# A change to a kernel

A Trainium2 kernel in raw Bass. Each change is traced through the code before it is run; then its result is given, and at the end why.

## The inputs

From the reference program:

~~~python
D_MODEL = 1024
BATCH = 1
SEQ = 1024
DEPTH = 2
DEC_BATCH = 8
DEC_SEQ = 8
PAST_LEN = 8192
PAGE_SIZE = 128
GLA_HEADS = 4
GLA_DK = 32
GLA_DV = 64
GLA_WIDTH = GLA_HEADS * GLA_DV
GLA_LOWRANK = 16
GLA_GATE_TAU = 16.0
GLA_CHUNK = 32
LRU_WIDTH = 256
LRU_BLOCKS = 4
LRU_BLOCK_W = LRU_WIDTH // LRU_BLOCKS
CONV_WIDTH = 4
LRU_C = 8.0
MLA_HEADS = 8
MLA_NOPE = 64
MLA_ROPE = 32
MLA_V = 64
MLA_WIDTH = MLA_HEADS * MLA_V
MLA_Q_LORA = 256
MLA_KV_LORA = 128
ROPE_THETA = 10000.0
ATTN_Q_BLOCK = 128
MIX_WIDTH = GLA_WIDTH + LRU_WIDTH + MLA_WIDTH
D_FF = -(-8 * D_MODEL // (3 * 256)) * 256
DEEPNORM_ALPHA = (2.0 * DEPTH) ** 0.25
DEEPNORM_BETA = (8.0 * DEPTH) ** -0.25
IN_SIZES = (GLA_HEADS * GLA_DK, GLA_HEADS * GLA_DK, GLA_WIDTH, GLA_WIDTH, GLA_LOWRANK,
            LRU_WIDTH, LRU_WIDTH, MLA_Q_LORA, MLA_KV_LORA, MLA_ROPE)
IN_COLS = sum(IN_SIZES)
kernel_name = 'hybrid_gla_rglru_mla_deepnorm_adaln_step'
~~~

The reference program's inputs, by name, type and shape:

~~~text
x_prompt: float32 [1, 1024, 1024]
x_sample: float32 [8, 8, 1024]
c_prompt: float32 [1, 1024]
c_sample: float32 [8, 1024]
state_gla: float32 [2, 8, 4, 32, 64]
state_lru: float32 [2, 8, 256]
state_conv: float32 [2, 8, 3, 256]
cache_ckv: float32 [2, 640, 128, 128]
cache_krope: float32 [2, 640, 128, 32]
page_table: int32 [8, 64]
ln_in_g: float32 [1024]
ln_in_b: float32 [1024]
w_ada: float32 [2, 1024, 6144]
b_ada: float32 [2, 6144]
w_in: float32 [2, 1024, 1712]
gla_w_gate: float32 [2, 16, 128]
gla_b_gate: float32 [2, 128]
gla_norm_g: float32 [2, 64]
lru_conv_w: float32 [2, 4, 256]
lru_conv_b: float32 [2, 256]
lru_w_a: float32 [2, 4, 64, 64]
lru_b_a: float32 [2, 256]
lru_w_x: float32 [2, 4, 64, 64]
lru_b_x: float32 [2, 256]
lru_lambda: float32 [2, 256]
mla_q_norm_g: float32 [2, 256]
mla_w_uq: float32 [2, 256, 8, 96]
mla_kv_norm_g: float32 [2, 128]
mla_w_uk: float32 [2, 128, 8, 64]
mla_w_uv: float32 [2, 128, 8, 64]
w_out: float32 [2, 1024, 1024]
ln1_g: float32 [2, 1024]
ln1_b: float32 [2, 1024]
ffn_w_gu: float32 [2, 1024, 5632]
ffn_w_down: float32 [2, 2816, 1024]
ln2_g: float32 [2, 1024]
ln2_b: float32 [2, 1024]
~~~

## The kernel

This version passes the check below. Parts that the changes do not touch are left out, as marked.

~~~python
from contextlib import ExitStack
import numpy as np
import concourse.bass as bass
from concourse import mybir
F32 = mybir.dt.float32
BF16 = mybir.dt.bfloat16
F32R = mybir.dt.float32r
I32 = mybir.dt.int32
ALU = mybir.AluOpType
ACT = mybir.ActivationFunctionType
AX = mybir.AxisListType
P = 128
D = 1024
KD = D // P
DEPTH = 2
assert DEPTH == 2
TP = 1024
SB, ST = 8, 8
TS = SB * ST
T = TP + TS
NBLK = 9
SMP = NBLK - 1
GROUPS = [(0, 384), (384, 384), (768, 320)]
PAST, PAGE = 8192, 128
# ... lines 25 to 29 left out
H, NOPE, ROPE, VD = 8, 64, 32, 64
HALF = ROPE // 2
QL, L = 256, 128
ROPE_THETA = 10000.0
DFF = 2816
NF = DFF // P
# ... lines 36 to 39 left out
KT_N = PAST // P
NCH = 4
CT = 768
CA = 512
CB = LOWRANK + QL + L + ROPE
# ... lines 45 to 50 left out
def up(n):
    return -(-n // 32) * 32
# ... lines 53 to 92 left out
def build(nc, a, out, n_phys):
    ctx = ExitStack()
    with ctx:
        base0 = -(-nc.sbuf_base // 64) * 64
        def at(name, off, shape, dt=F32):
            return nc.alloc_sbuf_tensor_at(name, shape, dt, offset=base0 + off)[:]
        o_xt, o_ht, o_c = 0, KD * T * 4, 2 * KD * T * 4
        XT = at("xT", o_xt, [P, KD, T])
        HT = at("hT", o_ht, [P, KD, T])
# ... lines 102 to 112 left out
        IDX = at("piece_row", o, [P, SB, NCH + 1], I32); o += up(SB * (NCH + 1) * 4)
# ... lines 114 to 121 left out
        r1 = -(-o // 64) * 64
# ... lines 123 to 132 left out
        r2 = -(-o // 64) * 64
        end = nc.sbuf_usable_end - base0
# ... lines 135 to 137 left out
        def bank(i, n=1):
            return PSUM[:, i:i + n, :].rearrange("p b x -> p (b x)")
# ... lines 140 to 143 left out
        def sem(name):
            s = held[-1].enter_context(nc.semaphore(name))
            taken.append(s.num)
            return s
# ... lines 148 to 177 left out
        LT_ORDER = (0, 1, 2, 3, 6, 7, 8, 4, 5)
# ... lines 179 to 349 left out
        def three_passes(pe, o, wh, wl, xh, xl, first, last):
            wh, wl, xh, xl = (v.bitcast(F32R) for v in (wh, wl, xh, xl))
            pe.matmul(o, wh, xh, start=first, stop=False)
            pe.matmul(o, wh, xl, start=False, stop=False)
            return pe.matmul(o, wl, xh, start=False, stop=last)
# ... lines 355 to 363 left out
        def of(name, at=None):
            v = a[name] if name in a else out[name]
            names = "abcdefg"[:len(v.shape) - 1]
            return v[bass.ds(layer[0] if at is None else at, 1)].rearrange(f"o {' '.join(names)} -> (o {names[0]}) {' '.join(names[1:])}")
        layer = [None]
# ... lines 369 to 412 left out
        WBR, WBL = at("w_in_B", o_tokb - KD * CB * 4, [P, KD, CB]), at("w_in_B_lo", o_tokb - KD * CB * 4, [P, KD, CB])
# ... lines 414 to 431 left out
        def stage_in():
# ... lines 433 to 439 left out
            s_wb = [sem(f"w_in_B_{k}_in") for k in range(KD)]
            s_wa, s_wt, s_p = sem("w_in_A_in"), [sem(f"w_in_T_{i}_in") for i in range(3)], sem("params_in")
            s_hh, s_hl, s_bh, s_bl, s_ah, s_al, s_th, s_tl = (sem(x) for x in (
                "in_h_rounded", "in_h_rest", "w_B_rounded", "w_B_rest", "w_A_rounded", "w_A_rest", "w_T_rounded", "w_T_rest"))
            def wbh(k):
                return WBH0[:, k, :] if k < KB0 else WBH1[:, k - KB0, :]
# ... lines 446 to 452 stand in the diff
                    sp.dma_start(PRM[:, Q_ADA + M_G1:Q_ADA + 48],
                                 of("params", ada_row(M_G1))[:, Q_ADA + M_G1:Q_ADA + 48]).then_inc(s_p, 16)
                    sp.dma_start(PRM[:, Q_ADA + 48:Q_N], of("params")[:, Q_ADA + 48:Q_N]).then_inc(s_p, 16)
                    for i in range(NT):
                        if i == 1:
                            sp.dma_start(GK, of("mla_kv_norm_g").partition_broadcast(P)).then_inc(s_mg, 16)
                            sp.dma_start(GQ, of("mla_q_norm_g").partition_broadcast(P)).then_inc(s_mg, 16)
                        if i == 0:
                            sp.wait_ge(s_mm, NBLK)
                        elif i < 3:
                            sp.wait_ge(s_mm, GT0)
                        else:
                            sp.wait_ge(s_mm, GT0 + 3 * (i - 2))
                        sp.dma_start(WTR[i % 3], of("w_in_T")[:, :, i * P:i * P + P]).then_inc(s_wt[i % 3], 16)
                    sp.wait_ge(s_p, 48)
                @block.tensor
                def _(pe):
# ... lines 470 to 528 left out
                def _(act):
# ... lines 530 to 532 left out
                    def latent_squares(step):
# ... lines 534 to 544 left out
                        if step == 6:
                            act.activation(RQ[:, 1], RQ[:, 1], ACT.Sqrt, scale=1.0 / L, bias=EPS[:, 1:2])
# ... lines 547 to 555 stand in the diff
                    for g in range(len(items)):
# ... lines 557 to 564 left out
                def _(dve):
                    def split(i):
                        dve.wait_ge(s_th, i + 1)
                        dve.tensor_tensor(WTL[i % 3].bitcast(F32R), WTR[i % 3], WTH[i % 3],
                                          ALU.subtract).then_inc(s_tl, 1)
# ... lines 570 to 583 left out
                    def latent_norm(g):
# ... lines 585 to 596 left out
                        for blk in {27: range(0, 5), 29: range(5, NBLK)}.get(g, ()):
                            dq = TOKB[:, blk, B_DQ:B_DQ + QL]
                            ins = dve.scalar_tensor_tensor(dq, dq, RQ[:, 0, blk:blk + 1], GQ, ALU.mult, ALU.mult)
                            if blk == NBLK - 1:
# ... lines 601 to 610 stand in the diff
                    for g in range(len(items)):
# ... lines 612 to 619 left out
                def _(pool):
                    pool.memset(TOKB[TS:P, SMP, :], 0.0).then_inc(s_mz, 1)
                    pool.wait_ge(s_mz, 1)
                    pool.wait_ge(s_mm, GT0)
                    pool.memset(LXP[:, :, 0:3], 0.0)
# ... lines 625 to 691 left out
                def _(sp):
                    sp.dma_start(CVS, of("conv_state")).then_inc(s_li, 16)
                    sp.dma_start(WG[0:LOWRANK], of("gla_w_gate")).then_inc(s_in, 16)
                    sp.dma_start(WG[LOWRANK:LOWRANK + 1], of("gla_b_gate")).then_inc(s_in, 16)
                    sp.dma_start(WLRU, of("w_lru")).then_inc(s_li, 16)
                    sp.dma_start(H0, of("lru_state")).then_inc(s_li, 16)
                    sp.dma_start(GN, of("gla_norm_g").partition_broadcast(P)).then_inc(s_si, 16)
                    sp.dma_start(SSC, of("gla_state")).then_inc(s_si, 16)
                    ada_load(sp, pairs, s_aw, s_aa)
                    sp.wait_ge(s_cv, 1)
                    sp.dma_start(of("conv_out"), CVO).then_inc(s_out, 16)
                    sp.wait_ge(s_hn, 1)
                    sp.dma_start(of("lru_out"), HN).then_inc(s_out, 16)
                    sp.wait_ge(s_s, SMP)
                    sp.dma_start(of("gla_prompt"), SR[:, 4 * SMP % 12]).then_inc(s_out, 16)
                    sp.wait_ge(s_s, NBLK)
                    sp.dma_start(of("gla_sample"), SSC).then_inc(s_out, 16)
                    sp.wait_ge(s_out, 64)
# ... lines 710 to 1153 left out
        HP = H // 2
# ... lines 1155 to 1157 left out
        assert o <= o_tokb, (o, o_tokb)
        o = r2
        QNT = at("q_normT", o, [P, 2, T]); o += up(2 * T * 4)
# ... lines 1161 to 1166 stand in the diff
        PRL = at("probs_long", o_tokb, [P, 2, TP])
        PRS = at("probs_short", o_tokb + 2 * TP * 4, [P, 2, TP // 2])
        assert 3 * TP * 4 <= r2 - o_tokb
        WUKT = at("w_ukT", o_ht + 7 * T * 4, [NOPE, H, P])
        assert H * P <= T
# ... lines 1172 to 1174 left out
        def stage_mla_prompt():
            s_inw, s_inv, s_inq = sem("w_uk_in"), sem("w_uv_in"), sem("w_uq_in")
            s_out, s_z = sem("mla_rows_stored"), sem("mla_zeroed")
            s_t, s_ta, s_td, s_kx = (sem(x) for x in (
                "mla_turned", "mla_turn_read_act", "mla_turn_read_dve", "krT_spread"))
            s_v, s_va, s_vd = sem("v_in_psum"), sem("v_read_act"), sem("v_read_dve")
            s_pj, s_pa, s_pd, s_rp = (sem(x) for x in ("head_proj", "head_read_act", "head_read_dve", "rope_added"))
# ... lines 1182 to 1188 stand in the diff
            t_dve = [g for g in range(len(turns)) if g not in t_act]
# ... lines 1190 to 1196 left out
            proj = [("k", 0, 0), ("k", 1, 0)] + [("q", n, f) for n in (2, 0, 1) for f in range(2)] + [("l", 0, 0), ("l", 0, 1)]
            AHEAD = 6
            NPJ = len(proj)
            order = [(hp, j) for hp in range(HP) for j in range(NPJ)]
# ... lines 1201 to 1206 left out
            on_pool = [i for i, (hp, j) in enumerate(order) if proj[j][0] == "q"]
# ... lines 1208 to 1219 left out
            with nc.Block() as block:
                @block.sync
                def _(sp):
                    sp.dma_start(WUK0, of("mla_w_uk")[:, 0:4 * NOPE]).then_inc(s_inw, 16)
                    sp.dma_start(WUK1, of("mla_w_uk")[:, 4 * NOPE:8 * NOPE]).then_inc(s_inw, 16)
                    sp.dma_start(WUV, of("mla_w_uv")).then_inc(s_inv, 16)
                    sp.dma_start(WUQ, of("mla_w_uq")).then_inc(s_inq, 16)
                    kv, kr = TOKB[:, :, B_KV:B_KV + L], KRN
                    sp.dma_start(of("kr_prompt").rearrange("(b p) l -> p b l", p=P), kr[:, 0:SMP]).then_inc(s_out, 16)
                    sp.dma_start(of("kr_sample"), kr[0:TS, SMP, :]).then_inc(s_out, 16)
                    sp.dma_start(of("ckv_prompt").rearrange("(b p) l -> p b l", p=P), kv[:, 0:SMP]).then_inc(s_out, 16)
                    sp.dma_start(of("ckv_sample"), kv[0:TS, SMP, :]).then_inc(s_out, 16)
                    sp.wait_ge(s_out, 64)
                @block.gpsimd
                def _(pool):
# ... lines 1235 to 1241 left out
                    for n, i in enumerate(on_pool):
                        hp, j = order[i]
                        _, g, f = proj[j]
# ... lines 1245 to 1247 left out
                        pool.tensor_tensor(QT[64:96, s, t0:t0 + w], QT[64:96, s, t0:t0 + w],
                                           RTMP[64:96, 0:w], ALU.add).then_inc(s_rp, 1)
                        if g == 2:
                            pool.wait_ge(s_rp, n + 1)
                            for q in range(4):
                                ins = pool.tensor_copy(QRB[32 * q:32 * q + 32, :, q % 2, h, :],
                                                       QT[64:96, s, TP:T].rearrange("p (b t) -> p b t", b=SB))
# ... lines 1255 to 1260 stand in the diff
                        if g >= 8:
# ... lines 1262 to 1451 left out
                def _(dve):
# ... lines 1453 to 1488 left out
                    def take(i):
                        for t in t_of[i]:
                            _, j0, n = tb[t]
# ... lines 1492 to 1513 left out
                    dve.wait_ge(s_sn, SB)
# ... lines 1515 to 1534 stand in the diff
        MXD = at("dec_max", o, [P, 2, 1]); o += up(8)
        ALR = at("dec_rescale", o, [P, NS]); o += up(NS * 4)
        LSP = at("dec_sum_part", o, [P, NS]); o += up(NS * 4)
# ... lines 1538 to 1540 left out
        assert o <= r1
# ... lines 1542 to 1547 stand in the diff
            s_k, s_ka, s_kd, s_s = (sem(x) for x in ("keys_turned", "keysT_kept_act", "keysT_kept_dve", "dec_scores"))
            s_mx, s_al, s_ex, s_t, s_pa, s_pd = (sem(x) for x in (
                "dec_max_ready", "dec_rescale_ready", "dec_exp", "dec_probs_turned", "dec_probsT_act", "dec_probsT_dve"))
            s_v, s_acc = sem("dec_values"), sem("dec_accumulated")
            s_nx, s_ne, s_nt, s_nk, s_nv, s_na = (sem(x) for x in (
                "new_shifted", "new_exp", "new_turned", "new_probsT", "new_values", "new_accumulated"))
# ... lines 1554 to 1560 stand in the diff
                s, i = divmod(n, KG)
                if i in A_GROUPS:
                    return s_ka, 3 * s + A_GROUPS.index(i) + 1
# ... lines 1564 to 1606 stand in the diff
                        b = s // NCH
# ... lines 1608 to 1612 left out
                        for i, (q, k) in enumerate(((QRH, R4H), (QRL, R4H), (QRH, R4L))):
                            for y in range(2):
# ... lines 1615 to 1621 stand in the diff
                                                QLAT[:, b].rearrange("p h t -> p (h t)"), k4[:, :, 2 * y + f, :],
                                                start=False, stop=True, skip_group_check=True)
                        ins.then_inc(s_s, 1)
# ... lines 1625 to 1633 left out
                    def values(s):
# ... lines 1635 to 1638 left out
                        for n in range(8):
                            y, i = divmod(n, 4)
                            for f in range(2):
                                ins = pe.matmul(bank(7)[64 * f:64 * f + 64, (s % 2) * L:(s % 2) * L + L],
# ... lines 1643 to 1648 stand in the diff
                    ins.then_inc(s_nt, 1)
                    pe.wait_ge(s_nk, 1)
# ... lines 1651 to 1657 stand in the diff
                        scores(s)
                        if s + 1 < NS:
                            keys(s + 1)
# ... lines 1661 to 1664 left out
                    pe.wait_ge(s_mx, NS)
                    pe.transpose(bank(0)[0:SB, 0:P], NMR[:, :, NCH], ident).then_inc(s_fp, 1)
# ... lines 1667 to 1684 left out
                def key_group(eng, copy, s, i, done):
                    n = KG * s + i
                    eng.wait_ge(s_k, n + 1)
# ... lines 1688 to 1694 stand in the diff
                        eng.wait_ge(s_v, s - 1)
                    copy(PDT[:, s % 2, y].rearrange("p i k -> p (i k)"), bank(5 + y)).then_inc(done, 1)
                @block.scalar
                def _(act):
                    def rope_rounded(s):
                        n = KG * s + KG - 1
                        act.wait_ge(s_k, n + 1)
                        if s >= 2:
                            act.wait_ge(s_s, s - 1)
# ... lines 1704 to 1710 left out
                    for s in range(NS):
# ... lines 1712 to 1722 left out
                        if s + 1 < NS:
# ... lines 1724 to 1729 stand in the diff
                def _(dve):
# ... lines 1731 to 1735 left out
                    dve.tensor_tensor(SN2, SNEW, bc(NMR[0:TS, :, 0], TS), ALU.subtract).then_inc(s_nx, 1)
# ... lines 1737 to 1783 left out
                    dve.tensor_tensor(HMX[:, 2].rearrange("p (f q) -> p f q", f=2),
                                      HMX[:, 1, 0:64].unsqueeze(1).to_broadcast([SB, 2, 64]),
                                      HMX[:, 0].rearrange("p (f q) -> p f q", f=2), ALU.subtract).then_inc(s_f, 1)
# ... lines 1787 to 1789 left out
# ... lines 1790 to 1795 stand in the diff
                        dve.wait_ge(s_w, h + 1)
                        r = 64 * (h % 2)
                        dve.tensor_copy(HT[r:r + 64, 4 + h // 2, TP:T], bank(h % 4)[r:r + 64, 0:TS]).then_inc(s_wc, 1)
        NPAIR = 2 * NF
# ... lines 1800 to 1809 left out
        NR, NW = 6, 5
# ... lines 1811 to 1837 left out
        o = r1
        MXH, MXL = at("mix_hi", o, [P, KD, T]), at("mix_lo", o_ht, [P, KD, T])
        HH, HL = at("h_hi", o, [P, KD, T]), at("h_lo", o_ht, [P, KD, T])
        FBH = at("h_forms_hi", o, [P, 7, 4, 288])
        TBR, TBL = (at("h_forms" + x, o + 7 * 4 * 288 * 4, [P, 3, 4, 288]) for x in ("", "_lo"))
# ... lines 1843 to 1855 stand in the diff
        WDH = at("w_down_hi", o, [P, NW, 3, P]); o += NW * 3 * P * 4
# ... lines 1857 to 1863 stand in the diff
        SACC = at("down_samples", o + 4 * 1152, [P, KD - 1, TS])
        assert o + 4 * 1152 + (KD - 1) * TS * 4 <= r1
# ... lines 1866 to 1871 stand in the diff
            j = blk % 4
            return HT[:, 2 * j:2 * j + 2, TB0:TB0 + 512]
# ... lines 1874 to 1894 left out
        def down_units(q):
            if q < NQ // 2:
                return [(c, (0, 512), 4 + c % 4) for c in range(KD)]
            if q < NQ - 1:
                first = [(0, 0), (1, 0), (0, 1), (1, 1)] + [(u // 2, u % 2) for u in range(4, 2 * KD)]
                return [(c, HALVES[1][h], 4 + u % 4) for u, (c, h) in enumerate(first)]
            return [(c, LT_SPAN[1], 4 + c % 4) for c in range(KD)] + [(c, LT_SPAN[2], c % 4) for c in range(KD)]
# ... lines 1902 to 1913 stand in the diff
# ... lines 1914 to 1918 left out
            final = layer[0] == DEPTH - 1
# ... lines 1920 to 1927 left out
            if final:
                s_gd, s_gp, s_gk, s_yc, s_yo = (sem(x) for x in (
                    "gain_diagonals", "gain_rows_in_psum", "gain_rows_kept", "y_rows_ready", "y_stored"))
                turn2, stats2, root2, finish2, rows_read2 = row_norm("ln2", row_late, GBR[:, 0], GBR[:, 1], down_added, s_yc)
            else:
                (turn2, back2, stats2, scale2, root2, norm2, keep2, mod2, params2, samples2, kept2, rows_read2,
                 backs_read2, _) = group_norm("ln2", row_late, Q_LN2G, Q_LN2B, M_SH1, M_SC1, down_added, LN2_ROWS, ln2_back)
            rows2, back2_at = LN2_AT, {} if final else LN2_BACK
# ... lines 1936 to 1950 stand in the diff
                            g = KD * q + c
                            if g >= NW:
                                qp, cp = divmod(g - NW, KD)
                                sp.wait_ge(s_dn, U0[qp] + DONE[qp][cp])
                            src = a["w_down"][bass.ds(layer[0], 1), c, :, m0 % NF:m0 % NF + m1 - m0]
# ... lines 1956 to 1969 left out
                    for q in range(NQ):
# ... lines 1971 to 1977 left out
                        if q == NQ - 2:
                            sp.wait_ge(s_pp, 7 * (NPAIR - 1))
                            src = a["w_down"][bass.ds(layer[0], 1), :, :, NF - 2:NF]
# ... lines 1981 to 1986 stand in the diff
                @block.tensor
# ... lines 1988 to 1994 stand in the diff
# ... lines 1995 to 2016 left out
                    def products(m):
                        pb = m // NF
                        w = HALVES[pb][0][1]
                        for i in range(7):
# ... lines 2021 to 2027 left out
# ... lines 2028 to 2034 stand in the diff
# ... lines 2035 to 2044 left out
                        def bank_free(u):
                            if q == NQ - 1 and KD <= u < KD + 4:
                                pe.wait_ge(s_c12, NPAIR)
# ... lines 2048 to 2072 left out
                    if final:
# ... lines 2074 to 2076 left out
                                            start=True, stop=True)
# ... lines 2078 to 2085 stand in the diff
                                ins.then_inc(s_om, 1)
                    for u in range(2 * KD):
# ... lines 2088 to 2090 left out
                        ins.then_inc(s_om, 1)
# ... lines 2092 to 2114 left out
                def _(act):
                    def form_rounded(pb, p):
# ... lines 2117 to 2124 left out
                        else:
                            act.wait_ge(s_pp, 7 * NF)
# ... lines 2127 to 2131 left out
                    def w_rounded(j):
                        m, i = divmod(j, 7)
                        if i in (0, 4, 5):
                            act.wait_ge(s_set[m % 2], 64 * (m // 2 + 1))
                        else:
                            act.wait_ge(s_ws, 4 * m + {3: 1, 1: 2, 2: 3, 6: 4}[i])
                        if j >= NR:
# ... lines 2139 to 2145 stand in the diff
                        act.copy(WDH[:, g % NW, 0:n].bitcast(F32R), WDR[:, g % NW, 0:n]).then_inc(s_dh, 1)
                    def tail_rounded(h):
                        act.wait_ge(s_wt, 16)
# ... lines 2149 to 2172 left out
                    def step(m, i):
# ... lines 2174 to 2203 left out
                            mod1(act, r // 4, 2, TB0, TP, r % 4)
# ... lines 2205 to 2217 stand in the diff
                    norm1(act, 1)
# ... lines 2219 to 2272 left out
                def _(dve):
# ... lines 2274 to 2299 left out
                    def form_rest(pb, p):
                        i = ORDER[pb][p]
                        dve.wait_ge(s_fh, 7 * pb + p + 1)
# ... lines 2303 to 2320 stand in the diff
                        r = (j + 1) % NR
# ... lines 2322 to 2328 stand in the diff
                        dve.wait_ge(s_dh, g + 1)
                        dve.tensor_tensor(WDL[:, g % NW, 0:n].bitcast(F32R), WDR[:, g % NW, 0:n], WDH[:, g % NW, 0:n],
                                          ALU.subtract).then_inc(s_dl, 1)
                    def tail_rest(h):
                        v = slice(4 * h, 4 * h + 4)
                        dve.wait_ge(s_dh, KD * (NQ - 1) + h + 1)
                        dve.tensor_tensor(WLL[:, v].bitcast(F32R), WLR[:, v], WLH[:, v], ALU.subtract).then_inc(s_dl, 1)
                    def act_rest(m, h):
# ... lines 2337 to 2339 left out
                        dve.tensor_tensor(UL[:, f, v].bitcast(F32R), UR[:, f, v], UH[:, f, v],
                                          ALU.subtract).then_inc(s_ul, 1)
# ... lines 2342 to 2448 left out
                    def down(q):
# ... lines 2450 to 2459 left out
                        for u, (c, span, b) in enumerate(down_units(q)):
# ... lines 2461 to 2477 left out
                            if q == NQ - 1 and u == KD + 5:
                                if final:
                                    finish2(dve, lk2, 4)
                                else:
# ... lines 2482 to 2493 stand in the diff
                    for u in range(2 * KD):
                        dve.wait_ge(s_om, KD + u + 1)
# ... lines 2496 to 2575 left out
                def _(sp):
                    sp.dma_start(CROW, a["c_rows"]).then_inc(s_cr, 16)
                    sp.dma_start(CST[:, 0:P], a["consts"][:, 0:P]).then_inc(s_id, 16)
                    sp.dma_start(PRM[:, Q_LN1G:Q_LN1G + 16], a["ln_in"]).then_inc(s_ln, 16)
                    for blk in range(NBLK):
                        src = a["x_prompt"][blk * P:blk * P + P, :] if blk < SMP else a["x_sample"]
                        sp.dma_start(Z[0:rows(blk), blk, :], src).then_inc(s_x[blk], 16)
                    sp.dma_start(CST[:, C_SEL:C_N], a["consts"][:, C_SEL:C_N]).then_inc(s_sel, 16)
                    for j in range(NA1):
                        sp.dma_start(WADA[:, j], a["w_ada"][DEPTH - 1, 4 * j:4 * j + 4].rearrange(
                            "m p k n -> p m k n")).then_inc(s_w[j], 16)
                    sp.dma_start(PRM[:, Q_ADA:Q_ADA + 48], a["params"][DEPTH - 1, :, Q_ADA:Q_ADA + 48]).then_inc(s_ap, 16)
                    sp.dma_start(IBASE, a["idx_base"]).then_inc(s_pt, 16)
                    sp.dma_start(PT, a["page_of"]).then_inc(s_pt, 16)
                    sp.dma_start(CST[:, P:C_SEL], a["consts"][:, P:C_SEL]).then_inc(s_rest, 16)
                    sp.wait_ge(s_rest, 16)
# ... lines 2592 to 2807 left out
~~~

## The check

Each version is built for the chip and then run in the instruction-level simulator with its race detector on. The run must end, and the outputs must be finite and agree with the reference within bounds. A version can fail by a data race, a semaphore race, a deadlock, NaN or inf, wrong values, a read of memory that it has not written, or a refusal by the build. The simulator fills memory that was never written with NaN and refuses most reads of bytes that still belong to an earlier tile.

## Change 1, to the kernel above

~~~diff
--- before.py
+++ after.py
@@ -446,7 +446,7 @@
             with nc.Block() as block:
                 @block.sync
                 def _(sp):
-                    for k in range(KD):
+                    for k in range(KD if layer[0] == 0 else 0):
                         sp.dma_start(WBR[:, k], of("w_in_B")[:, k]).then_inc(s_wb[k], 16)
                     sp.dma_start(WAR, of("w_in_A")).then_inc(s_wa, 16)
                     sp.dma_start(PRM[:, 0:Q_ADA + M_G1], of("params")[:, 0:Q_ADA + M_G1]).then_inc(s_p, 16)
@@ -547,9 +547,12 @@
                             act.activation(RQ[:, 0], RQ[:, 0], ACT.Sqrt, scale=1.0 / QL,
                                            bias=EPS[:, 1:2]).then_inc(s_mr, 1)
                     for k in range(KD):
+                        if layer[0]:
+                            act.copy(wbh(k).bitcast(F32R), WBR[:, k]).then_inc(s_bh, 1)
                         act.copy(HIN[:, k].bitcast(F32R), HT[:, k]).then_inc(s_hh, 1)
-                        act.wait_ge(s_wb[k], 16)
-                        act.copy(wbh(k).bitcast(F32R), WBR[:, k]).then_inc(s_bh, 1)
+                        if layer[0] == 0:
+                            act.wait_ge(s_wb[k], 16)
+                            act.copy(wbh(k).bitcast(F32R), WBR[:, k]).then_inc(s_bh, 1)
                     act.wait_ge(s_wa, 16)
                     for k in range(KD):
                         act.copy(WAH[:, k].bitcast(F32R), WAR[:, k]).then_inc(s_ah, 1)
@@ -601,10 +604,14 @@
                                 ins.then_inc(s_mn, 1)
                     lk = chain(dve, "in_dve")
                     for k in range(KD):
+                        if layer[0]:
+                            dve.wait_ge(s_bh, k + 1)
+                            dve.tensor_tensor(WBL[:, k].bitcast(F32R), WBR[:, k], wbh(k), ALU.subtract).then_inc(s_bl, 1)
                         dve.wait_ge(s_hh, k + 1)
                         dve.tensor_tensor(HIL[:, k].bitcast(F32R), HT[:, k], HIN[:, k], ALU.subtract).then_inc(s_hl, 1)
-                        dve.wait_ge(s_bh, k + 1)
-                        dve.tensor_tensor(WBL[:, k].bitcast(F32R), WBR[:, k], wbh(k), ALU.subtract).then_inc(s_bl, 1)
+                        if layer[0] == 0:
+                            dve.wait_ge(s_bh, k + 1)
+                            dve.tensor_tensor(WBL[:, k].bitcast(F32R), WBR[:, k], wbh(k), ALU.subtract).then_inc(s_bl, 1)
                     for k in range(KD):
                         dve.wait_ge(s_ah, k + 1)
                         dve.tensor_tensor(WAL[:, k].bitcast(F32R), WAR[:, k], WAH[:, k], ALU.subtract).then_inc(s_al, 1)
@@ -1161,6 +1168,7 @@
         CKT = at("ckvT", o, [P, T]); o += up(T * 4)
         QT = at("qT", o, [P, 4, T]); o += up(4 * T * 4)
         KT = at("kT", o, [96, 4, TP]); o += up(4 * TP * 4)
+        o_wuq = o
         WUQ = at("w_uq", o, [P, 2, H, P]); o += up(2 * H * P * 4)
         WUK1 = at("w_uk_1", o, [P, 4 * NOPE]); o += up(4 * NOPE * 4)
         assert o <= end, (o, end)
@@ -1182,7 +1190,7 @@
             s_sc, s_mx, s_ex, s_rc, s_pn = (sem(x) for x in (
                 "scores_in_psum", "max_ready", "probs_ready", "sum_inverted", "probs_scaled"))
             s_pt, s_pc, s_o, s_or = (sem(x) for x in ("probs_turned", "probsT_ready", "o_in_psum", "o_read"))
-            s_sn, s_nc = sem("scores_new_psum"), sem("scores_new_kept")
+            s_sn, s_nc, s_pf = sem("scores_new_psum"), sem("scores_new_kept"), sem("first_pages_in")
             turns = [(kind, g, 0) for g in range(3) for kind in "kc"]
             turns += [("q", g, c) for g in range(3) for c in range(2)] + [("w", 0, 0), ("w", 1, 0)]
             t_act = [g for g, (kind, _, c) in enumerate(turns) if kind in "kw" or kind == "c" and g < 4]
@@ -1255,6 +1263,12 @@
                                 if q < 3:
                                     lk(ins)
                             ins.then_inc(s_z, 1)
+                    pool.wait_ge(s_pj, max(i for i, (hp, j) in enumerate(order) if proj[j][0] == "q") + 1)
+                    pool.wait_ge(s_rp, len(on_pool))
+                    pool.wait_ge(s_z, 2 + len([i for i in on_pool if proj[order[i][1]][1] == 2]))
+                    page_rows(pool, 0).then_inc(s_pf, 16)
+                    rope_rows(pool, 0).then_inc(s_pf, 16)
+                    pool.wait_ge(s_pf, 32)
                 @block.tensor
                 def _(pe):
                     for g, (kind, i, c) in enumerate(turns):
@@ -1515,20 +1529,27 @@
                     dve.tensor_tensor(SNEW.rearrange("p b q -> p (b q)"), bank(7)[0:TS, :],
                                       CST[0:TS, C_SM:C_SM + 512], ALU.add).then_inc(s_nc, 1)
         o = o_keep
-        NSL = 5
+        NSL, NPRE = 5, 4
         PW = KT_N * L // NCH
         TN = KT_N // NCH
         NS = SB * NCH
-        PG = at("pages", o, [P, NSL, PW]); o += up(NSL * PW * 4)
-        PK = at("pages_kr", o, [P, 2, KT_N * ROPE]); o += up(2 * KT_N * ROPE * 4)
-        K4 = at("keysT", o, [P, 2, TN, P]); o += up(2 * TN * P * 4)
+        places = [o + i * PW * 4 for i in range(5)]
+        SHUT, PAGES = places[2], [r2, places[0], places[1], places[3], places[4]]
+        PG = [at(f"pages_{i}", p, [P, PW]) for i, p in enumerate(PAGES)]
+        assert PAGES[0] + PW * 4 <= r2 + up(2 * T * 4)
+        PK = [at(f"pages_kr_{i}", p, [P, KT_N * ROPE]) for i, p in enumerate((o_wuq, SHUT))]
+        o += 5 * PW * 4
+        K4 = [at("keysT_0", o, [P, TN, P])]; o += TN * P * 4
+        assert o <= r2
+        o = r2 + PW * 4
+        K4 += [at("keysT_1", o, [P, TN, P])]; o += TN * P * 4
         R4H, R4L = at("keys_krT_hi", o, [P, 2, 4 * P]), at("keys_krT_lo", o + 8 * P * 4, [P, 2, 4 * P]); o += up(4 * 4 * P * 4)
         QRL = at("q_rope_lo", o_qrb, [P, SB, 2, H, ST])
         QRH = at("q_rope_hi", o, [P, SB, 2, H, ST]); o += up(SB * 2 * 64 * 4)
         o_pd = o
         PD = at("dec_probs", o, [P, 2, 2, 4 * P]); o += up(2 * 8 * P * 4)
         PDT = at("dec_probsT", o, [P, 2, 2, 4, P]); o += up(2 * 8 * P * 4)
-        assert o <= end, (o, end)
+        assert o <= o_wuq, (o, o_wuq)
         o = o_small
         ACC = at("o_running", o, [P, SB, L]); o += up(SB * L * 4)
         NMR = at("dec_neg_max", o, [P, SB, NCH + 1]); o += up(SB * (NCH + 1) * 4)
@@ -1542,6 +1563,15 @@
         SN2 = at("scores_new_shifted", o_pd, [TS, SB, TS])
         PNT = at("probs_newT", o_pd + TS * SB * 4, [TS, SB, TS])
         OLT = at("o_latT", o_keep, [P, SB, H, ST])
+        def page_rows(pool, s):
+            b, c = divmod(s, NCH)
+            rows_c = a["cache_ckv"].rearrange("l n (x r) d -> (l n x) (r d)", x=2 * NCH)
+            return pool.indirect_dma_start(PG[s % NSL], None, rows_c,
+                                           bass.IndirectOffsetOnAxis(ap=IDX[:, b, c:c + 1], axis=0))
+        def rope_rows(pool, b):
+            rows_k = a["cache_krope"].rearrange("l n (x r) d -> (l n x) (r d)", x=2)
+            return pool.indirect_dma_start(PK[b % 2], None, rows_k,
+                                           bass.IndirectOffsetOnAxis(ap=IDX[:, b, NCH:NCH + 1], axis=0))
         def stage_mla_sample():
             s_pg = [sem(f"pages_{i}_in") for i in range(NSL)]
             s_pk = [sem(f"pages_kr_{i}_in") for i in range(2)]
@@ -1554,7 +1584,7 @@
             s_f, s_fp, s_fw, s_fo, s_fk, s_w, s_wc = (sem(x) for x in (
                 "halves_dve", "halves_pe", "halves_weight", "o_lat_turned", "o_lat_kept", "dec_v_done", "dec_v_kept"))
             def tile(s, t):
-                return PG[:, s % NSL, t * L:t * L + L]
+                return PG[s % NSL][:, t * L:t * L + L]
             KG, A_GROUPS, D_GROUP = 5, (0, 1, 3), 2
             s_rh, s_rl, s_qh, s_ql = (sem(x) for x in ("krT_rounded", "krT_rest", "q_rope_rounded", "q_rope_rest"))
             def kept(n):
@@ -1564,43 +1594,53 @@
                 if i == KG - 1:
                     return s_rl, s + 1
                 return s_kd, s + 1
+            s_ow, s_fr = [sem(f"w_out_{k}_in") for k in range(NPRE)], sem("out_0_rounded")
+            s_oe = sem("w_out_last_columns_in")
             with nc.Block() as block:
+                @block.sync
+                def _(sp):
+                    sp.wait_ge(s_v, NS - 1)
+                    sp.wait_ge(s_s, NS - 1)
+                    for k in range(NPRE):
+                        sp.dma_start(wo(k)[0][:, 0:KD - 1], w_out_rows(k)[:, 0:KD - 1]).then_inc(s_ow[k], 16)
+                        if k == 0:
+                            sp.wait_ge(s_v, NS)
+                            sp.dma_start(WOR[:, 0, KD - 1], of("w_out")[:, 0:NPRE, D - P:D]).then_inc(s_oe, 16)
+                    for k in range(NPRE):
+                        sp.wait_ge(s_ow[k], 16)
+                    sp.wait_ge(s_oe, 16)
                 @block.gpsimd
                 def _(pool):
                     lk = chain(pool, "dec_pool")
-                    rows_c = a["cache_ckv"].rearrange("l n (x r) d -> (l n x) (r d)", x=2 * NCH)
-                    rows_k = a["cache_krope"].rearrange("l n (x r) d -> (l n x) (r d)", x=2)
-                    for s in range(NS):
+                    for s in range(1, NS):
                         b, c = divmod(s, NCH)
                         if s >= NSL:
                             pool.wait_ge(s_v, s - NSL + 1)
-                        pool.indirect_dma_start(PG[:, s % NSL, :], None, rows_c,
-                                                bass.IndirectOffsetOnAxis(ap=IDX[:, b, c:c + 1], axis=0)
-                                                ).then_inc(s_pg[s % NSL], 16)
+                        page_rows(pool, s).then_inc(s_pg[s % NSL], 16)
                         if c == 0:
                             if b >= 2:
                                 pool.wait_ge(s_k, KG * NCH * (b - 1))
-                            pool.indirect_dma_start(PK[:, b % 2, :], None, rows_k, bass.IndirectOffsetOnAxis(
-                                ap=IDX[:, b, NCH:NCH + 1], axis=0)).then_inc(s_pk[b % 2], 16)
+                            rope_rows(pool, b).then_inc(s_pk[b % 2], 16)
                     for i in range(2):
-                        pool.wait_ge(s_pk[i], 16 * SB // 2)
+                        pool.wait_ge(s_pk[i], 16 * len([b for b in range(1, SB) if b % 2 == i]))
                     for i in range(NSL):
-                        pool.wait_ge(s_pg[i], 16 * len(range(i, NS, NSL)))
+                        pool.wait_ge(s_pg[i], 16 * len([s for s in range(1, NS) if s % NSL == i]))
                     lk(pool.tensor_scalar(IDX[:, :, 0:NCH], IDX[:, :, 0:NCH], float(2 * NCH * n_phys), None, ALU.add))
                     pool.tensor_scalar(IDX[:, :, NCH:NCH + 1], IDX[:, :, NCH:NCH + 1], float(2 * n_phys), None, ALU.add)
                 @block.tensor
                 def _(pe):
                     def keys(s):
                         b, c = divmod(s, NCH)
-                        pe.wait_ge(s_pg[s % NSL], 16 * (s // NSL + 1))
+                        if s:
+                            pe.wait_ge(s_pg[s % NSL], 16 * (s // NSL + (1 if s % NSL else 0)))
                         for i in range(KG):
                             n = KG * s + i
                             if n >= 3:
                                 pe.wait_ge(*kept(n - 3))
-                            if i == 4 and c == 0:
-                                pe.wait_ge(s_pk[b % 2], 16 * (b // 2 + 1))
+                            if i == 4 and c == 0 and b:
+                                pe.wait_ge(s_pk[b % 2], 16 * (b // 2 + b % 2))
                             for j in range(4):
-                                src = tile(s, 4 * i + j) if i < 4 else PK[:, b % 2, (4 * c + j) * P:(4 * c + j) * P + P]
+                                src = tile(s, 4 * i + j) if i < 4 else PK[b % 2][:, (4 * c + j) * P:(4 * c + j) * P + P]
                                 ins = pe.transpose(bank(n % 3)[:, j * P:j * P + P], src, ident)
                             ins.then_inc(s_k, 1)
                     def scores(s):
@@ -1615,7 +1655,7 @@
                                 r = slice(64 * y, 64 * y + 64)
                                 pe.matmul(bank(3 + y), q[r, b].rearrange("p f h t -> p (f h t)").bitcast(F32R),
                                           k[r, s % 2, :].bitcast(F32R), start=(i == 0), stop=(i == 2))
-                        k4 = K4[:, s % 2].rearrange("p (i f) k -> p i f k", f=4)
+                        k4 = K4[s % 2].rearrange("p (i f) k -> p i f k", f=4)
                         for y in range(2):
                             for f in range(2):
                                 ins = pe.matmul(bank(3 + y)[64 * f:64 * f + 64, :].rearrange("p (i k) -> p i k", i=4),
@@ -1643,6 +1683,7 @@
                                                 PDT[:, s % 2, y, i, 64 * f:64 * f + 64], tile(s, 4 * i + 2 * y + f),
                                                 start=(n == 0), stop=(n == 7), skip_group_check=True)
                         ins.then_inc(s_v, 1)
+                    keys(0)
                     pe.wait_ge(s_ne, 1)
                     for b in range(SB):
                         ins = pe.transpose(bank(7)[0:TS, b * TS:b * TS + TS], SN2[:, b, :], CST[0:TS, C_ID:C_ID + TS])
@@ -1651,7 +1692,6 @@
                     for b in range(SB):
                         ins = pe.matmul(bank(3, 2)[0:64, b * L:b * L + L], PNT[:, b, :], CKS, start=True, stop=True)
                     ins.then_inc(s_nv, 1)
-                    keys(0)
                     pe.wait_ge(s_na, 1)
                     pe.wait_ge(s_ql, 1)
                     for s in range(NS):
@@ -1688,7 +1728,7 @@
                     if s >= 2:
                         eng.wait_ge(s_s, s - 1)
                     src = bank(n % 3)
-                    copy(K4[:, s % 2, 4 * i:4 * i + 4].rearrange("p t k -> p (t k)"), src).then_inc(done, 1)
+                    copy(K4[s % 2][:, 4 * i:4 * i + 4].rearrange("p t k -> p (t k)"), src).then_inc(done, 1)
                 def probs_turned(eng, copy, s, y, done):
                     eng.wait_ge(s_t, 2 * s + y + 1)
                     if s >= 2:
@@ -1724,6 +1764,10 @@
                             key_group(act, act.copy, s + 1, A_GROUPS[2], s_ka)
                             rope_rounded(s + 1)
                         probs_turned(act, act.copy, s, 1, s_pa)
+                    act.copy(MXH[:, 0].bitcast(F32R), HT[:, 0]).then_inc(s_fr, 1)
+                    act.wait_ge(s_ow[0], 16)
+                    act.wait_ge(s_oe, 16)
+                    act.copy(wo_hi(0).bitcast(F32R), wo(0)[0]).then_inc(s_fr, 1)
                     act.wait_ge(s_fp, 2)
                     act.activation(FND[:, 0, :], bank(1)[:, 0:SB], ACT.Exp).then_inc(s_fw, 1)
                 @block.vector
@@ -1790,6 +1834,9 @@
                     lk(dve.reciprocal(FND[:, 1, :], bank(2)[:, 0:SB]))
                     lk(dve.tensor_tensor(FND[:, 0, :], FND[:, 0, :], FND[:, 1, :], ALU.mult))
                     dve.tensor_tensor(ACC, ACC, bc(FND[:, 0, :], L), ALU.mult).then_inc(s_f, 1)
+                    dve.wait_ge(s_fr, 2)
+                    dve.tensor_tensor(MXL[:, 0].bitcast(F32R), HT[:, 0], MXH[:, 0], ALU.subtract)
+                    dve.tensor_tensor(wo(0)[1].bitcast(F32R), wo(0)[0], wo_hi(0), ALU.subtract)
                     dve.wait_ge(s_fo, 1)
                     dve.tensor_copy(OLT.rearrange("p b h t -> p (b h t)"), bank(5)).then_inc(s_fk, 1)
                     for h in range(H):
@@ -1843,13 +1890,17 @@
         o += KD * T * 4
         TAR, TAL = (at("h_forms_a" + x, o, [P, 2, 4, 256]) for x in ("", "_lo"))
         GBD = at("gain_diagonals", o, [P, 16, P]); o += 2 * 4 * 256 * 4
-        o_wo = o
-        WOR, WOL = at("w_out", o, [P, KD, KD, P]), at("w_out_lo", o, [P, KD, KD, P]); o += KD * D * 4
-        WOH = at("w_out_hi", o, [P, KD, KD, P]); o += KD * D * 4
+        o = o_w = r1 + 10 * 4 * 288 * 4
+        WOR, WOL = (at("w_out" + x, o, [P, 2, KD, KD // 2, P]) for x in ("", "_lo")); o += KD * D * 4
+        WOH = at("w_out_hi", o, [P, KD, D]); o += KD * D * 4
         T4X = at("h_form_tmp", o, [P, 4, 256])
         assert o + 4 * 256 * 4 <= end
         o = r1 + 10 * 4 * 288 * 4
-        WGR, WGL = (at("w_ffn" + x, o, [P, 2, 7, 4, P]) for x in ("", "_lo")); o += 2 * 7 * 4 * P * 4
+        sl = 4 * P * 4
+        WG_AT = [((0, 5, o), (5, 7, o + 8 * sl)), ((0, 2, o + 5 * sl), (2, 6, o + 10 * sl), (6, 7, o + 7 * sl))]
+        WGR, WGL = ([[(i0, i1, at(f"w_ffn{x}_{m}_{i0}", p, [P, i1 - i0, 4, P])) for i0, i1, p in WG_AT[m]] for m in range(2)]
+                    for x in ("", "_lo"))
+        o += 2 * 7 * sl
         WGH = at("w_ffn_hi", o, [P, NR, 4, P]); o += NR * 4 * P * 4
         WLH = at("w_tail_hi", o, [P, KD, 2, P])
         WDR, WDL = (at("w_down" + x, o, [P, NW, 3, P]) for x in ("", "_lo")); o += NW * 3 * P * 4
@@ -1857,7 +1908,7 @@
         UR, UL = (at("ffn_act" + x, o, [P, 3, NB1]) for x in ("", "_lo")); o += 3 * NB1 * 4
         UH = at("ffn_act_hi", o, [P, 3, NB1]); o += 3 * NB1 * 4
         WLR, WLL = (at("w_tail" + x, r1 + 10 * 4 * 288 * 4, [P, KD, 2, P]) for x in ("", "_lo"))
-        assert o <= end and o_wo >= r1 + KD * T * 4
+        assert o <= end and o_w >= r1 + KD * T * 4 + 2 * 4 * 256 * 4
         o = o_small
         UTS = at("ffn_u", o, [P, 4, 288])
         P1T, U3T, C22T, U2T = (UTS[:, i] for i in range(4))
@@ -1866,6 +1917,15 @@
         ZF = at("ln2_rows", r1, [P, 5, 2, 512])
         GBR = at("gain_rows", o_c + (C_SM + 4) * 4, [P, 2, D])
         assert C_SM + 4 + 2 * D <= C_N
+        def wg(parts, m, i, n=1):
+            i0, _, w = next(x for x in parts[m % 2] if x[0] <= i and i + n <= x[1])
+            return w[:, i - i0:i - i0 + n]
+        def wo(k):
+            return WOR[:, k // 4, :, k % 4], WOL[:, k // 4, :, k % 4]
+        def wo_hi(k):
+            return WOH[:, k].rearrange("p (c n) -> p c n", n=P)
+        def w_out_rows(k):
+            return of("w_out")[:, k].rearrange("p (c n) -> p c n", n=P)
         def row_in_h(blk):
             if blk < 4:
                 return HT[:, 2 * blk:2 * blk + 2, 0:512]
@@ -1902,12 +1962,12 @@
         BESIDE = [((2, 3, 4), (1, 2), (3, 4), 5, (5, 6, 7)), ((5, 7, 8), (3, 3), (9, 9), 10, (11, 13, 15))]
         DONE = [{c: u + 1 for u, (c, _, _) in enumerate(down_units(q))} for q in range(NQ)]
         def stage_out_ffn():
-            s_ow = [sem(f"w_out_{k}_in") for k in range(KD)]
+            s_ow = [sem(f"w_out_{k}_in") for k in range(NPRE, KD)]
             s_om, s_ev = sem("out_group_done"), sem("out_added")
             s_xh, s_xl, s_oh, s_ol = (sem(x) for x in ("mix_rounded", "mix_rest", "w_out_rounded", "w_out_rest"))
             s_set = [sem(f"w_ffn_{i}_in") for i in range(2)]
             s_wd = [sem(f"w_down_{i}_in") for i in range(NW)]
-            s_wt = sem("w_tail_in")
+            s_wt, s_nb = sem("w_tail_in"), sem("next_w_in_B_in")
             s_ts, s_fh, s_fl = (sem(x) for x in ("h_sums", "h_forms_rounded", "h_forms_rest"))
             s_ws, s_wh, s_wl = (sem(x) for x in ("w_ffn_sums", "w_ffn_rounded", "w_ffn_rest"))
             s_pp, s_p1, s_sa, s_sb = (sem(x) for x in ("ffn_product_done", "p1_kept", "silu_0_done", "silu_1_done"))
@@ -1936,15 +1996,14 @@
             with nc.Block() as block:
                 @block.sync
                 def _(sp):
-                    for k in range(KD):
-                        sp.dma_start(WOR[:, :, k, :], of("w_out")[:, k].rearrange("p (c n) -> p c n", n=P)
-                                     ).then_inc(s_ow[k], 16)
+                    for k in range(NPRE, KD):
+                        sp.dma_start(wo(k)[0], w_out_rows(k)).then_inc(s_ow[k - NPRE], 16)
                     def pair_in(m):
                         for slot, up_, k in ((0, 0, 0), (2, 1, 0), (4, 0, 4), (5, 1, 4)):
                             if m >= 2:
                                 sp.wait_ge(s_pp, 7 * (m - 2) + slot + 1)
                             src = a["w_gu"][bass.ds(layer[0], 1), 2 * (m % NF) + up_, :, k:k + 4]
-                            sp.dma_start(WGR[:, m % 2, slot], src.rearrange("o p k n -> (o p) k n")).then_inc(s_set[m % 2], 16)
+                            sp.dma_start(wg(WGR, m, slot)[:, 0], src.rearrange("o p k n -> (o p) k n")).then_inc(s_set[m % 2], 16)
                     def down_in(q, c0, c1):
                         m0, m1 = PAIRS[q]
                         for c in range(c0, c1):
@@ -1981,6 +2040,11 @@
                             sp.dma_start(WLR, src.rearrange("o c p f n -> p (o c) f n")).then_inc(s_wt, 16)
                         if final and q == QH + 5:
                             store(0, 4)
+                    if not final:
+                        sp.wait_ge(s_pp, 7 * NPAIR)
+                        for k in range(KD):
+                            sp.dma_start(WBR[:, k], of("w_in_B", layer[0] + 1)[:, k]).then_inc(s_nb, 16)
+                        sp.wait_ge(s_nb, 16 * KD)
                     if final:
                         store(4, NBLK)
                         sp.wait_ge(s_yo, NBLK * 16)
@@ -1988,7 +2052,7 @@
                 def _(pe):
                     def out_unit(o, c, k, span):
                         t0, w = span
-                        return three_passes(pe, o[:, 0:w], WOH[:, c, k, :], WOL[:, c, k, :],
+                        return three_passes(pe, o[:, 0:w], WOH[:, k, c * P:c * P + P], wo(k)[1][:, c],
                                             MXH[:, k, t0:t0 + w], MXL[:, k, t0:t0 + w], k == 0, k == KD - 1)
                     def norms_beside(q):
                         if q in LN1_AT or q in LN1_BACK or q in rows2 or q in back2_at:
@@ -2028,7 +2092,7 @@
                             pe.wait_ge(s_wl, j + 1)
                             xh, xl = form_hi(pb, i), form_lo(pb, i)
                             for k in range(4):
-                                ins = three_passes(pe, bank(j % 4)[:, 0:w], WGH[:, (j + 1) % NR, k], WGL[:, m % 2, i, k],
+                                ins = three_passes(pe, bank(j % 4)[:, 0:w], WGH[:, (j + 1) % NR, k], wg(WGL, m, i)[:, 0, k],
                                                    xh[:, k], xl[:, k], k == 0, k == 3)
                             ins.then_inc(s_pp, 1)
                     def down(q):
@@ -2078,8 +2142,9 @@
                         ins.then_inc(s_gp, 1)
                         pe.wait_ge(s_gk, 1)
                     for k in range(KD):
-                        pe.wait_ge(s_xl, k + 1)
-                        pe.wait_ge(s_ol, k + 1)
+                        if k:
+                            pe.wait_ge(s_xl, k)
+                            pe.wait_ge(s_ol, k)
                         for c in range(KD):
                             ins = out_unit(bank(c), c, k, (0, 512))
                             if k == KD - 1:
@@ -2139,7 +2204,7 @@
                             act.wait_ge(s_pp, j - NR + 1)
                         else:
                             act.wait_ge(s_om, 3 * KD if j == NR - 1 else 2 * KD)
-                        act.copy(WGH[:, (j + 1) % NR].bitcast(F32R), WGR[:, m % 2, i]).then_inc(s_wh, 1)
+                        act.copy(WGH[:, (j + 1) % NR].bitcast(F32R), wg(WGR, m, i)[:, 0]).then_inc(s_wh, 1)
                     def down_rounded(q, c):
                         g, n = KD * q + c, PAIRS[q][1] - PAIRS[q][0]
                         act.wait_ge(s_wd[g % NW], 16 * (g // NW + 1))
@@ -2205,13 +2270,14 @@
                         r = 4 * (m - PAIRS[QH + 6][0]) + i - 1
                         if not final and PAIRS[QH + 6][0] <= m < PAIRS[QH + 6][0] + 2 and 1 <= i <= 4:
                             mod2(act, r // 4, 0, 0, 512, r % 4)
-                    for k in range(KD):
+                    if final:
+                        act.wait_ge(s_gp, 1)
+                        act.copy(GBR.rearrange("p a d -> p (a d)"), bank(0, 4)).then_inc(s_gk, 1)
+                    for k in range(1, KD):
                         act.copy(MXH[:, k].bitcast(F32R), HT[:, k]).then_inc(s_xh, 1)
-                        if final and k == 0:
-                            act.wait_ge(s_gp, 1)
-                            act.copy(GBR.rearrange("p a d -> p (a d)"), bank(0, 4)).then_inc(s_gk, 1)
-                        act.wait_ge(s_ow[k], 16)
-                        act.copy(WOH[:, :, k, :].bitcast(F32R), WOR[:, :, k, :]).then_inc(s_oh, 1)
+                        if k >= NPRE:
+                            act.wait_ge(s_ow[k - NPRE], 16)
+                        act.copy(wo_hi(k).bitcast(F32R), wo(k)[0]).then_inc(s_oh, 1)
                     root1(act, 0)
                     root1(act, 1)
                     norm1(act, 0)
@@ -2303,18 +2369,18 @@
                         dve.tensor_tensor(form_lo(pb, i).bitcast(F32R), form_raw(pb, i), form_hi(pb, i),
                                           ALU.subtract).then_inc(s_fl, 1)
                     def w_sum(m, p):
-                        w = WGR[:, m % 2]
+                        w = [wg(WGR, m, i)[:, 0] for i in range(7)]
                         if p == 1:
                             dve.wait_ge(s_set[m % 2], 64 * (m // 2 + 1))
-                            ins = dve.tensor_tensor(w[:, 3], w[:, 2], w[:, 5], ALU.add)
+                            ins = dve.tensor_tensor(w[3], w[2], w[5], ALU.add)
                         if p == 2:
-                            ins = dve.tensor_tensor(w[:, 2], w[:, 0], w[:, 2], ALU.subtract)
+                            ins = dve.tensor_tensor(w[2], w[0], w[2], ALU.subtract)
                         if p == 3:
                             dve.wait_ge(s_ws, 4 * m + 1)
-                            ins = dve.tensor_tensor(w[:, 1], w[:, 3], w[:, 0], ALU.subtract)
+                            ins = dve.tensor_tensor(w[1], w[3], w[0], ALU.subtract)
                         if p == 4:
                             dve.wait_ge(s_ws, 4 * m + 2)
-                            ins = dve.tensor_tensor(w[:, 6], w[:, 4], w[:, 1], ALU.subtract)
+                            ins = dve.tensor_tensor(w[6], w[4], w[1], ALU.subtract)
                         ins.then_inc(s_ws, 1)
                     def w_rest(j, n):
                         m, i = divmod(j, 7)
@@ -2322,7 +2388,7 @@
                         dve.wait_ge(s_wh, j + n)
                         if i <= 1 < i + n or i <= 4 < i + n:
                             dve.wait_ge(s_ws, 4 * m + 4)
-                        dve.tensor_tensor(WGL[:, m % 2, i:i + n].bitcast(F32R), WGR[:, m % 2, i:i + n], WGH[:, r:r + n],
+                        dve.tensor_tensor(wg(WGL, m, i, n).bitcast(F32R), wg(WGR, m, i, n), WGH[:, r:r + n],
                                           ALU.subtract).then_inc(s_wl, n)
                     def down_rest(q, c):
                         g, n = KD * q + c, PAIRS[q][1] - PAIRS[q][0]
@@ -2482,12 +2548,11 @@
                                     scale2(dve, lk2, 5)
                             if q == NQ - 1 and u == KD + 6 and final:
                                 finish2(dve, lk2, 5)
-                    for k in range(KD):
-                        dve.wait_ge(s_xh, k + 1)
+                    for k in range(1, KD):
+                        dve.wait_ge(s_xh, k)
                         dve.tensor_tensor(MXL[:, k].bitcast(F32R), HT[:, k], MXH[:, k], ALU.subtract).then_inc(s_xl, 1)
-                        dve.wait_ge(s_oh, k + 1)
-                        dve.tensor_tensor(WOL[:, :, k, :].bitcast(F32R), WOR[:, :, k, :], WOH[:, :, k, :],
-                                          ALU.subtract).then_inc(s_ol, 1)
+                        dve.wait_ge(s_oh, k)
+                        dve.tensor_tensor(wo(k)[1].bitcast(F32R), wo(k)[0], wo_hi(k), ALU.subtract).then_inc(s_ol, 1)
                     for c in range(KD):
                         dve.wait_ge(s_om, c + 1)
                         residual(dve, lk, s_ev, TMPF, bank(c), c, (0, 512), M_G1)
~~~

### Trace

1. Hunks in order.
- `stage_in`: the eight `w_in_B` loads run only in layer 0. In layer 1 ACT and DVE take the weights before h (`s_bh`, `s_bl`, `s_hh`, `s_hl`).
- Prompt stage: `o_wuq` is named; `s_pf` is added; the pool queue prefetches page 0 and rope page 0 at its end.
- Decode layout: `PG`, `PK`, `K4` become lists of separate tensors, with slot 0 at `r2`, `PK[0]` on `WUQ`, and `K4[1]` at `r2 + PW * 4`.
- Decode: loads start at s=1 with adjusted counts; `keys(0)` moves ahead of the `s_ne` wait; SP loads w_out rows 0..3 (`s_ow`, `s_oe`); ACT and DVE prepare chunk 0 (`s_fr`).
- Out/FFN: new `WOR`/`WOL`/`WOH` layout and base, `WG_AT` pieces, accessors `wg`, `wo`, `wo_hi`; chunk 0 leaves the loops; SP loads the next `w_in_B` after all products (`s_nb`).

2. `stage_in`. In layer 1 ACT does `act.copy(wbh(k)...)` with no DMA wait. The bytes of `WBR` come from `of("w_in_B", layer[0] + 1)`, and SP holds its block until `sp.wait_ge(s_nb, 16 * KD)`, which is 128 for eight loads. DVE waits `s_bh` at k+1, then `s_hh` at k+1; ACT issues in that same order, so no cycle forms. `WBR` and `WBL` share bytes, and the subtraction comes after the rounding copy.

3. Does the early `WBR` load strike live FFN data? It is gated by `sp.wait_ge(s_pp, 7 * NPAIR)`, so every product has read its forms. `WBR` ends at `o_tokb`. The value of `o_tokb` is left out. If it falls in the forms range r1..r1+46080 and above `ZF` (r1..r1+20480), the load is safe. The printed lines neither confirm nor refute this.

4. Prefetch in the prompt stage. Slot 0 is `r2`..+8192, inside `QNT` (8704 bytes, asserted). `PK[0]` is 64*32*4 = 8192 bytes, exactly `WUQ` (2*8*128*4). Both are operands of the q projections. `pool.wait_ge(s_pj, max(...) + 1)` lies past the last q projection, since the matmuls complete in order. `s_pf` receives 32 in total and is waited at 32, so no partial count matters. `IDX` is not advanced until the end of the decode block, so both layers read the right rows.

5. Decode counts. s=5 is the first counted load of slot 0: `s // NSL + 0` = 1. s=1 waits 1 and s=6 waits 2 on slot 1. s=30 waits 6 on slot 0, whose loads are 5,10,..,30, six of them. For rope, b=1 waits 1, b=2 waits 1, b=3 waits 2, b=6 waits 3, b=7 waits 4. The closing waits count the same sets. Slot reuse still follows `s_v` at `s - NSL + 1`.

6. Space above `r2`: 8192 (slot 0) + 8192 (`K4[1]`) + 8192 (`R4`) + 4096 (`QRH`) + 8192 + 8192 = 45056. `o_wuq - r2` = 8704 + 4352 + 17408 + 16384 = 46848. The assertion holds with 1792 bytes to spare. Below, `o_keep` + 49152 must not pass `r2`; both values are left out.

7. Could `keys(0)` before `s_ne` deadlock? Groups 3 and 4 wait on `kept(0)` and `kept(1)`, both ACT copies. If ACT waited for `s_nt` before those copies, PE would be stuck. The seven lines before ACT's loop are left out. What is shown needs only `s_ne` from ACT's side, which depends on DVE's `s_nx` and not on PE. Banks 0..2 are separate from bank 7 and banks 3..4, so no bank conflict appears.

8. w_out early. `WOR` half 0 spans r1+46080..62464, with column 7 at 60416. The first load waits for `s_v` and `s_s` at 31, so values(30) and scores(30) are done: slot 0 and `K4[0]` are free. The last column, and rows 1..3, follow `sp.wait_ge(s_v, NS)`, after which pages and `K4[1]` are unused. ACT's `WOH` copy waits `s_ow[0]` and `s_oe`, so it also follows all values.

9. `act.copy(MXH[:, 0]...)` has no new wait and writes r1..r1+4352. It follows `probs_turned` for s=31, hence scores(31), so query operands there are finished. Were `o_keep` below r1+4352, the page of s=31 (`places[0]`) would still be read by values(31), and `OLT` would overwrite the result. `o_keep` is left out, so this stays open. DVE's in-place `MXL` waits `s_fr` at 2, after ACT read `HT[:, 0]`.

10. Final-part cycle: ACT's `s_fw` now waits for SP, SP for `s_v` = 32, PE for `PDT` copies that precede all of this. DVE needs `s_fw` before `s_fr`, and ACT increments `s_fr` without DVE. No loop closes.

11. Out stage. k=1 waits `s_xl`/`s_ol` at 1; k=7 waits 7; seven increments each. Chunk 0 is complete before the previous block ends. Operand shapes: `WOH[:, k, c * P:c * P + P]` and `wo(k)[1][:, c]` are both [P, 128].

12. `WG_AT`: m=0 takes pieces 0-4 and 8-9 of 2048 bytes, m=1 takes 5-6, 10-13 and 7; all 14 are distinct. `w_rest` reads rings without wrap if pairs start at odd j, giving even-m groups 0, 1-2, 3-4, 5-6 and odd-m groups 0-1, 2-3, 4-5, 6, all within pieces. `WLR` covers pieces 0-3, all of even m, and waits for pair 42.

13. Is `WGH` over w_out safe? Slot 1 is r1+76800..78848, `WOL` half 1 column 7; slots 2 and 3 are `WOH` row 0, every column. The wait shown is `s_om` at `2 * KD` for j<5, short of the 24 units. Those bytes are read until 24. ACT reaches j=0 only after `root1(act, 1)` and `norm1(act, 1)`, whose statistics need every column of a later token span. If PE turns those rows after the units, PE's in-order completion supplies 24. The PE lines there, and SP's first `pair_in` wait, are left out.

14. Weighing. Printed counts, shapes and the upper space sum close. The riskiest new access is the `WGH` write of step 13, where the explicit wait is too small and the close is by `root1(act, 1)`/`norm1(act, 1)` coming earlier on ACT. Next are the `MXH[:, 0]` copy and the first `pair_in`. None is shown to fail, so the forecast is a pass, with a data race as the main alternative.

Verdict before the run: it passes the check (chance of passing: 66 in 100).

### Result

The version failed with a data race.

~~~text
RaceCondition: Single-core race (core 0)
READ(w_out_lo_192) without proper synchronization with prior op WRITE(w_ffn_hi_205) which is Activation instruction #737, but this READ is only synchronized with Activation instructions through #732.
Prior Instruction I-17946 : ACT TensorCopy wait:S[out_group_done]>=16 out=[dt.float32r@w_ffn_hi_205_set+512:[[3072, 128], [1, 512]]] in=[dt.float32@w_ffn_0_0_195_set:[[2560, 128], [1, 512]]]  update:S[w_ffn_rounded]++1
Current Instruction I-11232 :  PE Matmult out=[dt.float32@psum_set+1024:[[4096, 128], [1, 288]]] in=[dt.float32r@mix_hi_181_set+4864:[[8704, 128], [1, 288]], dt.float32r@w_out_lo_192_set+7680:[[8192, 128], [1, 128]]] start_tensor_calc=False stop_tensor_calc=False tile_size=(128, 128) tile_position=(0, 0) 
~~~

## Trying a fix

Step 13 found it: `w_ffn_hi_205`+512 is slot 1, written after `out_group_done`>=16; `w_out_lo_192`+7680 is row 4, column 7, read for the span from token 512. Slots 2 to 5 share the fault, so all must wait for `3 * KD`.

~~~diff
--- before.py
+++ after.py
@@ -2204,5 +2204,5 @@
                             act.wait_ge(s_pp, j - NR + 1)
                         else:
-                            act.wait_ge(s_om, 3 * KD if j == NR - 1 else 2 * KD)
+                            act.wait_ge(s_om, 3 * KD)
                         act.copy(WGH[:, (j + 1) % NR].bitcast(F32R), wg(WGR, m, i)[:, 0]).then_inc(s_wh, 1)
                     def down_rounded(q, c):
~~~

All 24 output groups now precede every first write of a `WGH` slot, which covers columns 6 and 7 of `WOL` half 1 and rows 0 and 1 of `WOH`. No address or count changes. A deadlock would need a left-out DVE wait for `s_wh` before a residual that PE's last groups wait for; that looks unlikely. The first `w_down` loads, now over rows 2 and 3 of `WOH`, and the early `w_in_B` load remain the larger risks of a second race. Chance of passing: 77 in 100.

The patched version passed the check.

The pass confirms that waiting for all 24 groups closes the race and causes no deadlock; the patched version was not run on a chip. It cures the fault and gives up the overlap of four copies with the last groups. "Slots 2 to 5 share the fault" is too wide: if columns run in order, slots 2 and 4 hold columns 0 to 3, safe at 16. In-order ACT makes their longer wait free. The forecast's risks of a deadlock and of a second race rested on left-out lines.

## Why change 1 failed

The deciding rule, from the Trainium skill's architecture page, is that engines run independently and only semaphores order them. Before the change `WOR` began at r1+43008 and `WOH` at r1+75776, by column, so slots 1 to 5 lay in `WOH` columns 0 to 2, finished by 16 groups if columns run in order. A chip could multiply by overwritten weights.

The trace in hindsight. Step 13 named the exact pair and called the wait "short of the 24 units". It then closed the pair with "ACT reaches j=0 only after `root1(act, 1)` and `norm1(act, 1)`, whose statistics need every column of a later token span". No printed chain of waits gave that. `step` calls `mod1(act, r // 4, 2, TB0, TP, r % 4)` and PE tests `q in LN1_AT`, so normalisation work also runs beside the FFN products; `norm1(act, 1)` was no proof of 24 groups. The race report refutes the claim, and step 14 leaned on it for its forecast.

Step 13 judged slots 2 and 3 together and left out slots 4 and 5. Slot 2 holds row 0, columns 0 to 3, finished by 16 if columns run in order, two units each. Slots 3 and 5 hold columns 4 to 7 of rows 0 and 1, so 16 was too small a count for them, as for slot 1. Whether DVE's sums behind `s_ws` ordered those copies later rests on left-out lines. The patched version keeps the shared addresses and orders the first copy into each slot after all 24 groups.

To carry over. When an aliased weight buffer changes base or axis order, recompute which columns each overlaying slot covers and compare the last group reading them with the slot's semaphore threshold. A larger count supplied by another dependency needs a printed chain of waits.
